# A change to a kernel

A Trainium2 kernel in raw Bass. Each change is traced through the code before it is run; then its result is given, and at the end why.

## The inputs

From the reference program:

~~~python
D_MODEL = 1024
BATCH = 1
SEQ = 256
DEPTH = 2
GRID_W = 64
CTX_LEN = 256
N_HEADS = 8
QK_NOPE = 64
QK_ROPE = 32
V_DIM = 64
Q_RANK = 384
KV_RANK = 256
QK_DIM = QK_NOPE + QK_ROPE
ROPE_BASE = 10000.0
Q_BLOCK = 128
CONV_WIDTH = 512
CONV_K = 3
FOURIER_GROUPS = 4
FOURIER_GROUP_CH = 128
FOURIER_WIDTH = FOURIER_GROUPS * FOURIER_GROUP_CH
N_EXPERTS = 32
TOP_K = 4
F_EXPERT = 256
F_SHARED = 256
ROUTED_SCALE = 2.5
N_BRANCHES = 3
EPS = 1e-6
KV_END = KV_RANK + QK_ROPE
Q_END = KV_END + Q_RANK
CB_END = Q_END + CONV_WIDTH
CC_END = CB_END + CONV_WIDTH
CX_END = CC_END + CONV_WIDTH
FOUR_END = CX_END + FOURIER_WIDTH
PROJ_WIDTH = FOUR_END + N_BRANCHES * D_MODEL
kernel_name = "hybrid_mla_conv_fourier_moe_dit"
_drawn_inputs = setup_inputs
def setup_inputs(seed: int = 0) -> dict:
    key = jax.random.key(seed)
    ks = jax.random.split(key, 29)
    f32 = jnp.float32
    def nrm(k, shape, scale):
        return jax.random.normal(k, shape, f32) * scale
    D, L = D_MODEL, DEPTH
    return {
        "x": nrm(ks[0], (BATCH, SEQ, D), 1.0),
        "c": nrm(ks[1], (BATCH, D), 1.0),
        "ctx": nrm(ks[2], (BATCH, CTX_LEN, D), 1.0),
        "c_ctx": nrm(ks[3], (D,), 1.0),
        "w_ada": nrm(ks[4], (L, D, 6 * D), 0.5 * D ** -0.5),
        "b_ada": nrm(ks[5], (L, 6 * D), 0.02),
        "g_pre_mix": 1.0 + nrm(ks[6], (L, D), 0.02),
        "g_post_mix": 1.0 + nrm(ks[7], (L, D), 0.02),
        "g_pre_ffn": 1.0 + nrm(ks[8], (L, D), 0.02),
        "g_post_ffn": 1.0 + nrm(ks[9], (L, D), 0.02),
        "w_in": nrm(ks[10], (L, D, PROJ_WIDTH), D ** -0.5),
        "b_gate": nrm(ks[11], (L, N_BRANCHES * D), 0.02),
        "g_q": 1.0 + nrm(ks[12], (L, Q_RANK), 0.02),
        "w_uq": nrm(ks[13], (L, Q_RANK, N_HEADS * QK_DIM), Q_RANK ** -0.5),
        "g_kv": 1.0 + nrm(ks[14], (L, KV_RANK), 0.02),
        "w_ukv": nrm(ks[15], (L, KV_RANK, N_HEADS * (QK_NOPE + V_DIM)), KV_RANK ** -0.5),
        "w_mla_out": nrm(ks[16], (L, N_HEADS * V_DIM, D), (N_HEADS * V_DIM) ** -0.5),
        "conv_w": nrm(ks[17], (L, CONV_K, CONV_WIDTH), CONV_K ** -0.5),
        "w_conv_out": nrm(ks[18], (L, CONV_WIDTH, D), CONV_WIDTH ** -0.5),
        "w_four_out": nrm(ks[19], (L, FOURIER_WIDTH, D), FOURIER_WIDTH ** -0.5),
        "w_out": nrm(ks[20], (L, D, D), D ** -0.5),
        "w_router": nrm(ks[21], (L, D, N_EXPERTS), D ** -0.5),
        "b_router": nrm(ks[22], (L, N_EXPERTS), 0.01),
        "w_gate_e": nrm(ks[23], (L, N_EXPERTS, D, F_EXPERT), D ** -0.5),
        "w_up_e": nrm(ks[24], (L, N_EXPERTS, D, F_EXPERT), D ** -0.5),
        "w_down_e": nrm(ks[25], (L, N_EXPERTS, F_EXPERT, D), F_EXPERT ** -0.5),
        "w_gate_s": nrm(ks[26], (L, D, F_SHARED), D ** -0.5),
        "w_up_s": nrm(ks[27], (L, D, F_SHARED), D ** -0.5),
        "w_down_s": nrm(ks[28], (L, F_SHARED, D), F_SHARED ** -0.5),
    }
def setup_inputs(seed=0):
    import zlib
    import numpy as np
    out = dict(_drawn_inputs(seed))
    spreads = {}
    factors = {'g_post_ffn': 4.169, 'b_gate': 3.202, 'g_q': 8.0, 'g_kv': 8.0}
    for name, (base, spread) in spreads.items():
        noise = np.random.default_rng([zlib.crc32(name.encode()), seed]).standard_normal(out[name].shape)
        drawn = base * np.exp(spread * noise) if base else spread * noise
        out[name] = __import__('jax').numpy.asarray(drawn.astype(out[name].dtype))
    for name, factor in factors.items():
        out[name] = (out[name] * factor).astype(out[name].dtype)
    return out
~~~

## The kernel

This version passes the check below. Parts that the changes do not touch are left out, as marked.

~~~python
import numpy as np
import concourse.bass as bass
from concourse import mybir
from concourse.alu_op_type import AluOpType as ALU
from contextlib import ExitStack
DM, DEPTH, GRID_W = 1024, 2, 64
H, NOPE, ROPE, VD = 8, 64, 32, 64
QK = NOPE + ROPE
QR, KVR = 384, 256
CONV = 512
FG, FC = 4, 128
NE, TOPK, FE = 32, 4, 256
ROUTED_SCALE, EPS = 2.5, 1e-6
ROPE_BASE = 10000.0
P = 128
KC = DM // P
NTILE = 4
SEQ = 256
# ... lines 19 to 22 left out
BANKS = 8
# ... lines 24 to 43 left out
class Groups:
    def __init__(self):
        self.at, self.count, self.emptied_at = {}, {"act": 0, "dve": 0}, []
        self.shift, self.bank_at = 0, {}
    def add(self, owner, *key):
        self.at[key] = len(self.emptied_at)
        self.bank_at[key] = (len(self.emptied_at) + self.shift) % BANKS
        self.count[owner] += 1
        self.emptied_at.append((owner, self.count[owner]))
# ... lines 53 to 87 left out
def plan():
    g = Groups()
    alternate = lambda k: "act" if k % 2 else "dve"
    for l in range(DEPTH):
        act = ACTIVE[l]
        def add(owner, *key):
            g.add(owner, l, *key)
# ... lines 95 to 100 stand in the diff
                    g.add("dve", "pick", 0)
        if l == 0:
            for k in range(KC):
                if k == 4:
                    g.add("dve", "ada", 3)
# ... lines 106 to 108 left out
        else:
            g.shift = -len(g.emptied_at) % BANKS
# ... lines 111 to 159 left out
        g.add("dve", l, "columns")
        g.add("dve", l, "rank")
        g.add("act", l, "sgu", 0, 0)
        g.add("dve", l, "table")
        g.add("dve", l, "turn")
# ... lines 165 to 173 stand in the diff
    ACT, AX = mybir.ActivationFunctionType, mybir.AxisListType.X
    G = plan()
    ctx = ExitStack()
    def sb(name, shape, dt=f32):
        return ctx.enter_context(nc.sbuf_tensor(name, shape, dt))
    def sb_over(name, shape, first, views):
        with ExitStack() as lent:
            if first:
                lent.enter_context(nc.sbuf_tensor(name + "_skip", [P, first], f32))
            under = [lent.enter_context(nc.sbuf_tensor(n, size, f32r)) for n, size in views]
        return (sb(name, shape), *under)
    def one(name):
        return ctx.enter_context(nc.semaphore(name))
    def by_layer(name):
        return [one(f"{name}_{l}") for l in range(DEPTH)]
    with ctx:
        xres = sb("xres", [P, NTILE, DM])
        hT, h_lo = sb_over("hT", [P, KC, NTILE * P], 0, [("h_lo", [P, KC, NTILE * P])])
# ... lines 192 to 232 left out
        pick_w = placed[:, 0:16].rearrange("p (t k) -> p t k", k=TOPK)
        pos = placed[:, 16:32].rearrange("p (t k) -> p t k", k=TOPK)
# ... lines 235 to 283 left out
        onehot = route[:, 384:896].rearrange("p (t k e) -> p t k e", t=NTILE, k=TOPK)
        tri = qkv[:, 0:256]
        column_of, rank_of = qkv[:, 256:256 + P], qkv[:, 384:384 + P]
        id_of = qkv[:, 704:720].rearrange("p (t k) -> p t k", k=TOPK)
        over = qkv[:, 720:724]
        sooner, is_at = (qkv[:, c:c + 64].rearrange("p (t k j) -> p t k j", t=NTILE, k=TOPK) for c in (728, 808))
        order_of = qkv[:, 792:808].rearrange("p (t k) -> p t k", k=TOPK)
        row_of_item_in = [w.rearrange("p a b -> p (a b)").rearrange("p (n c) -> p n c", c=P) for w in (m_lo[:, 4:8, :], m_lo[:, 2:4, :])]
        id_of_item = oT_lo[:, :, :].rearrange("p a b -> p (a b)").rearrange("p (n c) -> p n c", c=P)
        absent = qkv[:, 512:512 + P]
        oh_tmp = tmp2[:, 0, :].rearrange("p (t k e) -> p t k e", t=NTILE, k=TOPK)
# ... lines 295 to 298 left out
        dn_s = hT[:, 0:4, :].rearrange("p a b -> p (a b)").rearrange("p (k n) -> p k n", k=2)
# ... lines 300 to 308 left out
        xT = [oT_b[:, DM * j:DM * j + DM] for j in range(2)]
        x_hi = [oT_lo[:, 2 * j:2 * j + 2, :].rearrange("p a b -> p (a b)") for j in range(2)]
        x_lo = [h_lo[:, 4 + 2 * j:6 + 2 * j, :].rearrange("p a b -> p (a b)") for j in range(2)]
# ... lines 312 to 315 left out
        aT_e = [head[:, 1024 + 256 * j:1280 + 256 * j] for j in range(2)]
        y_e = [bT[:, 2 * j:2 * j + 2, :].rearrange("p a b -> p (a b)") for j in range(2)]
        y_hi = [bT_lo[:, 2 * j, :] for j in range(2)]
        y_lo = [bT_lo[:, 2 * j + 1, :] for j in range(2)]
        slot_token = [h_lo[:, 4, 256 * j:256 * j + 256] for j in range(2)]
        token_iota = qkv[:, 728:984]
# ... lines 322 to 327 stand in the diff
        ahead_up = early_acc[:, 2048:4096].rearrange("p (k n) -> p k n", k=KC)
        ahead_dn = [w.rearrange("p (k n) -> p k n", k=2) for w in
                    (xres[:, 2:4, :].rearrange("p t d -> p (t d)"), qkv[:, 2048:4096])]
        gu_lo = [ring_lo[:, u, :].rearrange("p (a k n) -> p a k n", a=2, k=KC) for u in range(UNROLL)]
        dn = [w.rearrange("p (k n) -> p k n", k=2) for w in
# ... lines 333 to 344 left out
        y_rows = nc.dram_tensor("y_rows_0", (P * ACTIVE[0] * TOPK, DM), f32, kind="Internal").ap()
        ps = ctx.enter_context(nc.psum_tensor("ps", [P, BANKS * 512], f32))
        psum_full = one("psum_full")
# ... lines 348 to 392 left out
        weights_placed, token_placed, mixed = one("weights_placed"), one("token_placed"), one("mixed")
# ... lines 394 to 396 left out
        xt_act, xt_dve = by_layer("xt_act"), by_layer("xt_dve")
# ... lines 398 to 404 left out
        def wait_full(eng, *key):
            eng.wait_ge(psum_full, G.at[key] + 1)
        def wait_emptied(eng, *key):
            owner, n = G.emptied_at[G.at[key]]
            eng.wait_ge(emptied[owner], n)
# ... lines 410 to 413 left out
        item_at, last_reader, loads, before = {}, [], [], []
# ... lines 415 to 564 left out
        def wait_combined(eng, l, t):
            if t == ON_POOL:
                eng.wait_ge(added_by_pool, 2 * TOPK)
# ... lines 568 to 575 left out
        def _(sp):
# ... lines 577 to 588 left out
            for l in range(DEPTH):
# ... lines 590 to 611 left out
                def load_gate_up(u, b, e, first=False):
                    if not first:
                        sp.wait_ge(gu_full[l], 4 * b + (u - 3 + off))
                    elif l:
                        if b < 0:
                            wait_full(sp, l, "sgu", 1, 1)
# ... lines 618 to 623 left out
                    else:
                        wait_full(sp, l, "sgu", 1, 1)
# ... lines 626 to 663 left out
                wait_emptied(sp, l, "items")
# ... lines 665 to 694 left out
        def _(pool):
# ... lines 696 to 713 left out
            for l in range(DEPTH):
# ... lines 715 to 777 left out
                wait_emptied(pool, l, "items")
# ... lines 779 to 811 left out
                seq = prologue(l)
# ... lines 813 to 822 left out
        def _(act_e):
# ... lines 824 to 838 left out
            for l in range(DEPTH):
                act = ACTIVE[l]
                n_tok = P * act
# ... lines 842 to 901 left out
                for k in range(KC):
                    nc.scalar.activation(h_hi_of[l][:, k, 0:n_tok], hT[:, k, 0:n_tok], ACT.Copy).then_inc(h_hi_ready[l], 1)
                def split_in(i):
                    if i < len(IN_TILES):
                        if i >= 2:
                            wait_full(act_e, l, *IN_TILES[i - 2])
                        nc.scalar.activation(in_hi(i), in_columns(act_e, l, i), ACT.Copy).then_inc(w_hi_ready[l], 1)
                def take_kv(t):
                    wait_full(act_e, l, "kv", t)
                    square(bank(l, "kv", t)[:, 0:KVR], 4 + t, KVR)
                    nc.scalar.activation(kvlat[:, t, :], bank(l, "kv", t)[:, 0:KV_END], ACT.Copy).then_inc(emptied["act"], 1)
                for t in range(act):
                    take_kv(t)
                for t in range(act):
# ... lines 916 to 919 left out
                    nc.scalar.activation(qlat[:, t, :], bank(l, "q", t)[:, 0:QR], ACT.Copy).then_inc(emptied["act"], 1)
# ... lines 921 to 943 left out
                for t in range(NTILE):
                    for j in range(2):
# ... lines 946 to 948 left out
                        nc.scalar.activation(vtok[:, t, 4 * j:4 * j + 4, :], src[:, :, NOPE:], ACT.Copy).then_inc(emptied["act"], 1)
                        take_sums("kvup", t, j)
                n = 0
                for f in range(FG):
                    for s in range(act // 2):
                        wait_full(act_e, l, "four1", f, s)
                        nc.scalar.activation(four_ab[n], bank(l, "four1", f, s), ACT.Copy).then_inc(emptied["act"], 1)
# ... lines 956 to 958 left out
                for kind, u in attention_steps(l):
                    h, s = units[u]
                    if kind == "T":
                        wait_full(act_e, l, "qT", h)
                        nc.scalar.activation(headT[0:QK, h % 2, 0, 0:n_tok], bank(l, "qT", h)[0:QK, 0:n_tok],
                                             ACT.Copy).then_inc(emptied["act"], 1)
# ... lines 965 to 974 left out
                    elif kind == "PT":
                        nk = 4 if s == 0 else 2
                        wait_full(act_e, l, "PT", h, s, 1)
                        nc.scalar.activation(probsT[:, u % 2, 0:nk, P:2 * P],
                                             bank(l, "PT", h, s, 1)[:, 0:P * nk].rearrange("p (k q) -> p k q", q=P),
                                             ACT.Copy).then_inc(emptied["act"], 1)
                    else:
                        take_sums("O", h, s)
                def split_gate(n):
                    if n < 3 * KC:
                        if n >= 2:
                            wait_full(act_e, l, "g", *divmod(n - 2, KC))
                        nc.scalar.activation(w_hi[:, n % 2, :, :], gate_columns(act_e, l, n), ACT.Copy).then_inc(w_hi_ready[l], 1)
# ... lines 988 to 990 left out
                def split_branch(n):
# ... lines 992 to 995 left out
                    nc.scalar.activation(v_hi[:, :, :], w, ACT.Copy).then_inc(v_hi_ready[l], 1)
# ... lines 997 to 1024 left out
                for j in range(2):
                    for k in range(KC):
                        wait_out_weights(act_e, l, j, k)
                        if j == 0:
                            act_e.wait_ge(merged[l], KC + k + 1)
                            nc.scalar.activation(h_hi_of[l][:, k, 0:n_tok], mT_of[l][:, k, 0:n_tok], ACT.Copy).then_inc(h_hi_ready[l], 1)
                        w, high, _ = out_weights(l, j, k)
                        nc.scalar.activation(high, w, ACT.Copy).then_inc(w_hi_ready[l], 1)
                wait_emptied(act_e, l, "y", 2, KC - 1)
                for t in range(act):
                    if t >= 2:
                        act_e.wait_ge(x_updated[l], t - 1)
                    for j in range(2):
                        wait_full(act_e, l, "out", t, j)
                        square(bank(l, "out", t, j), 12 + 2 * t + j, 512)
                        nc.scalar.activation(rows[:, t % 2, 512 * j:512 * j + 512], bank(l, "out", t, j), ACT.Copy)\
# ... lines 1041 to 1047 left out
                nc.scalar.activation(score_T[:, 0:n_tok], bank(l, "rt")[:, 0:n_tok], ACT.Copy).then_inc(emptied["act"], 1)
                for t in range(act):
                    for j in range(2):
                        wait_full(act_e, l, "hrow", t, j)
                        nc.scalar.activation(hrow[t][:, 512 * j:512 * j + 512], bank(l, "hrow", t, j), ACT.Copy)\
# ... lines 1053 to 1058 left out
                act_e.wait_ge(id_ready, NTILE * TOPK * l + 1)
                def split_pairs(u, b, n=None):
                    act_e.wait_ge(gu_loaded[0][u], 32 * b + 32)
                    for j in range(4):
# ... lines 1063 to 1067 left out
                        nc.scalar.activation(pair(e_hi, j), pair(gu[u], j), ACT.Copy).then_inc(e_hi_ready, 1)
                for f in range(2):
                    if l == 0 and f == 1:
                        wait_emptied(act_e, l, "items")
                        split_pairs(0, 0, 0)
                    wait_full(act_e, l, "sgu", f, 0)
                    nc.scalar.activation(silu_s[:, f, 0:n_tok], bank(l, "sgu", f, 0)[:, 0:n_tok], ACT.Silu).then_inc(emptied["act"], 1)
                wait_emptied(act_e, l, "items")
                more = nc.scalar.value_load(more_u[0:1, 0:1], min_val=0, max_val=4)
                half = wide[l] // 2
                fw = CAP[l] * 2
                off = AHEAD[l]
                def take_x(u, b, n=None):
                    act_e.wait_ge(xt_full[l], 4 * b + (u + 1 + off))
                    if n is None or n >= 2:
                        act_e.wait_ge(gu_full[l], 4 * b + (u - 1 + off))
# ... lines 1084 to 1090 stand in the diff
                        act_e.wait_ge(a_ready[l], 4 * b + (u - 1 + off))
                    nc.scalar.activation(silu_e[u % 2][:, 0:fw], ps[:, 512 * (u % 2):512 * (u % 2) + fw], ACT.Silu)\
                        .then_inc(silu_ready[l], 1)
                def take_y(u, b, n=None):
                    act_e.wait_ge(y_full[l], 4 * b + (u + 1 + off))
                    if l:
                        if n is None or n >= 2:
                            act_e.wait_ge(mixed, 4 * b + (u - 1 + off))
                        nc.scalar.activation(y_hi[u % 2], ps[:, Y_AT[1]:Y_AT[1] + 512], ACT.Copy).then_inc(y_act[l], 1)
# ... lines 1100 to 1102 left out
                    nc.scalar.activation(y_e[u % 2][:, 0:512], ps[:, Y_AT[0]:Y_AT[0] + 512], ACT.Copy).then_inc(y_act[l], 1)
                last = more + (BLOCKS - 1)
                if l == 0:
                    for n in range(UNROLL):
                        take_x(n, 0, n)
# ... lines 1108 to 1112 left out
                    with nc.scalar.Fori(1, more + BLOCKS) as b:
                        for u in range(UNROLL):
                            take_x(u, b)
# ... lines 1116 to 1120 left out
                else:
                    seq = prologue(l)
                    for n in range(len(seq)):
                        take_x(*seq[n], n)
                        if n >= 1:
                            silus(*seq[n - 1], n - 1)
                        if n >= 2:
                            take_y(*seq[n - 2], n - 2)
                    with nc.scalar.Fori(1, more + BLOCKS) as b:
                        for u in range(UNROLL):
                            take_x(u, b)
# ... lines 1132 to 1136 left out
                def move_out(t):
                    wait_acc(act_e, 0, t)
                    nc.scalar.activation(acc[:, t, :], acc_of_tile(t), ACT.Copy).then_inc(moved, 1)
# ... lines 1140 to 1163 left out
        def _(pe):
            opened = [0]
            def group(*key):
                n = G.at[key]
                assert n == opened[0]
                opened[0] += 1
                if n >= BANKS:
                    owner, count = G.emptied_at[n - BANKS]
                    pe.wait_ge(emptied[owner], count)
                return bank(*key)
            def arrived(*key):
                return wait_arrived(pe, *key)
            def chain(dst, pairs):
                for n, (a, b) in enumerate(pairs):
                    ins = nc.tensor.matmul(dst, a, b, start=n == 0, stop=n == len(pairs) - 1)
                return ins
            for l in range(DEPTH):
                act = ACTIVE[l]
                n_tok = P * act
                tile = lambda t: slice(P * t, P * t + P)
                def ada(a):
# ... lines 1185 to 1190 left out
                    ins.then_inc(psum_full, 1)
                def pick(a):
# ... lines 1193 to 1199 left out
                    if a % 2:
                        ins.then_inc(psum_full, 1)
                def sum_chunks(*key):
                    for lc, pair in chunks_after(l, *key):
# ... lines 1204 to 1208 left out
                        ins.then_inc(psum_full, 1)
# ... lines 1210 to 1216 left out
                def transpose_late(n, tiles):
# ... lines 1218 to 1227 left out
                    for k in range(KC):
                        cols = xn[:, tiles - 1, :].rearrange("p (q k) -> p k q", k=KC)[:, k, :]
                        nc.tensor.transpose(dst[k][:, tile(tiles - 1)], cols, ident[:, :]).then_inc(psum_full, 1)
                def transpose_h(n, tiles):
                    for k in range(KC):
# ... lines 1233 to 1242 left out
                        ins.then_inc(psum_full, 1)
                if l == 0:
                    pe.wait_ge(consts_loaded, 80)
                def transpose_half(name, t0):
                    pe.wait_ge(xn_ready[l], t0 + 2)
                    for j in range(4):
# ... lines 1249 to 1253 left out
                        ins.then_inc(psum_full, 1)
                def kv(t):
# ... lines 1256 to 1263 left out
                    ins.then_inc(psum_full, 1)
# ... lines 1265 to 1273 left out
                for t in range(act):
                    dst = group(l, "q", t)
                    w = arrived(l, "q")
                    chain(dst[:, 0:QR], [(hT[:, k, tile(t)], w[:, k, :]) for k in range(KC)]).then_inc(psum_full, 1)
# ... lines 1278 to 1280 left out
                for i, (name, f) in enumerate(IN_TILES):
# ... lines 1282 to 1293 left out
                    ins.then_inc(psum_full, 1)
                    sum_chunks(name, f)
                pe.wait_ge(lat_ready, l + 1)
                for c in range(2):
# ... lines 1298 to 1300 left out
                    ins.then_inc(psum_full, 1)
                for c in range(3):
# ... lines 1303 to 1305 left out
                    ins.then_inc(psum_full, 1)
                    sum_chunks("cqT", c)
                for t in range(NTILE):
                    for j in range(2):
# ... lines 1310 to 1312 left out
                        chain(dst, [(ckvT[:, c, tile(t)], w[:, c, 512 * j:512 * j + 512]) for c in range(2)]).then_inc(psum_full, 1)
                        sum_chunks("kvup", t, j)
                for t in range(act):
                    for j in range(2):
# ... lines 1317 to 1319 left out
                        chain(dst[:, 0:4 * QK], [(cqT[:, c, tile(t)], w[:, c, 4 * QK * j:4 * QK * (j + 1)]) for c in range(3)])\
                            .then_inc(psum_full, 1)
                pe.wait_ge(dft_loaded, 16 * (l + 1))
                for f in range(FG):
                    wait_emptied(pe, l, "f", f)
                    for s in range(act // 2):
# ... lines 1326 to 1329 left out
                        ins.then_inc(psum_full, 1)
                        sum_chunks("four1", f, s)
                for f in range(FG):
# ... lines 1333 to 1339 left out
                    ins.then_inc(psum_full, 1)
# ... lines 1341 to 1344 left out
                for kind, u in attention_steps(l):
                    h, s = units[u]
                    nk = 4 if s == 0 else 2
                    if kind == "T":
                        for name, rows_of_head, dim in (("kT", ktok, NTILE), ("qT", qtok, act)):
# ... lines 1350 to 1352 left out
                            ins.then_inc(psum_full, 1)
                    elif kind == "S":
# ... lines 1355 to 1357 left out
                        for t in range(2):
                            dst = group(l, "S", h, s, t)
                            nc.tensor.matmul(dst[:, 0:512 - k0], headT[0:QK, h % 2, 0, tile(2 * s + t)],
                                             headT[0:QK, h % 2, 1, k0:512], start=True, stop=True).then_inc(psum_full, 1)
                    elif kind == "PT":
                        for t in range(2):
# ... lines 1364 to 1367 left out
                            ins.then_inc(psum_full, 1)
                    else:
# ... lines 1370 to 1372 left out
                        for k in range(nk):
                            for i in range(2):
                                ins = nc.tensor.matmul(dst[i][VD * i:VD * i + VD, 0:SEQ], vtok[:, (NTILE - nk) + k, h - 1 + i, :],
                                                       probsT[:, i, k, :], start=k == 0, stop=k == nk - 1, skip_group_check=True)
                                if k == nk - 1:
                                    ins.then_inc(psum_full, 1)
# ... lines 1379 to 1381 left out
                for b in range(3):
                    for dc in range(KC):
# ... lines 1384 to 1391 left out
                        ins.then_inc(psum_full, 1)
# ... lines 1393 to 1401 left out
                        ins.then_inc(psum_full, 1)
                        sum_chunks("y", b, dc)
                for t in range(act):
                    for j in range(2):
# ... lines 1406 to 1416 left out
                        ins.then_inc(psum_full, 1)
                transpose_late(2, act)
                dst = group(l, "rt")
                for k in range(KC):
                    wait_emptied(pe, l, "h", 2, k)
                    g = NE * (k % 4)
                    ins = nc.tensor.matmul(dst[g:g + NE, 0:n_tok], wr[:, k, :], hT[:, k, 0:n_tok], start=k < 4, stop=k >= 4,
                                           skip_group_check=True)
                ins.then_inc(psum_full, 1)
                for t in range(act):
                    for j in range(2):
                        dst = group(l, "hrow", t, j)
                        for k in range(4):
                            ins = nc.tensor.transpose(dst[:, tile(k)], hT[:, 4 * j + k, tile(t)], ident[:, :])
                        ins.then_inc(psum_full, 1)
                    if t == 0:
                        dst = group(l, "score")
# ... lines 1434 to 1436 left out
                        ins.then_inc(psum_full, 1)
                def shared_in(f, a):
                    dst = group(l, "sgu", f, a)
                    pe.wait_ge(shared_loaded, 32 * (l + 1))
                    w = gu[1 if l else 3]
                    chain(dst[:, 0:n_tok], [(w[:, a, k, P * f:P * f + P], hT[:, k, 0:n_tok]) for k in range(KC)]).then_inc(psum_full, 1)
                ones, above = tri[:, 0:P], tri[:, P:2 * P]
                dst = group(l, "columns")
                pe.wait_ge(tri_loaded, 16 * (l + 1))
                nc.tensor.matmul(dst[:, 0:P], ones, above, start=True, stop=True).then_inc(psum_full, 1)
                dst = group(l, "rank")
                pe.wait_ge(mask_ready, l + 1)
                for t in range(act):
                    chain(dst[:, NE * t:NE * t + NE], [(ones, mask[:, a, :]) for a in range(t)] + [(above, mask[:, t, :])])
# ... lines 1451 to 1454 left out
                ins.then_inc(psum_full, 1)
                shared_in(0, 0)
                dst = group(l, "table")
                for n in range(act * TOPK):
                    pe.wait_ge(id_ready, NTILE * TOPK * l + n + 1)
                    ins = nc.tensor.matmul(dst[:, 0:P], id_of_item[:, n, :], row_of_item_in[l][:, n, :], start=n == 0, stop=n == act * TOPK - 1)
                ins.then_inc(psum_full, 1)
                dst = group(l, "turn")
                pe.wait_ge(needed_ready, l + 1)
                nc.tensor.matmul(dst[:, 0:1], above, needed, start=True, stop=True)
                nc.tensor.matmul(dst[:, 1:2], ones, needed, start=True, stop=True).then_inc(psum_full, 1)
                shared_in(0, 1)
                dst = group(l, "items")
                pe.wait_ge(turn_ready, l + 1)
                for a in range(2):
                    ins = nc.tensor.matmul(dst[0:1, MAX_ITEMS * a:MAX_ITEMS * (a + 1)], item_t[:, 2 + a:3 + a], turn,
# ... lines 1471 to 1485 stand in the diff
                def transpose_x(u, b, n=None):
                    pe.wait_ge(x_gathered[l][u], 16 * b + (16 + once_more(l, u)))
                    if n is None or n >= 1:
                        pe.wait_ge(xt_act[l], 4 * b + (u + off))
# ... lines 1490 to 1496 stand in the diff
                    o = 512 * (u % 2)
                    if not narrow:
                        pe.wait_ge(xt_dve[l], 4 * b + u + 1)
                        for k in range(KC):
                            if k % 2 == 0:
                                pe.wait_ge(e_lo_ready, 16 * b + (4 * u + k // 2 + 1))
                            hi, lo = x_hi[u % 2][:, tile(k)], x_lo[u % 2][:, tile(k)]
                            nc.tensor.matmul(ps[:, o:o + 512], hi, e_hi[:, :, k, :], start=k == 0, stop=False)
                            nc.tensor.matmul(ps[:, o:o + 512], hi, gu_lo[u][:, :, k, :], start=False, stop=False)
                            ins = nc.tensor.matmul(ps[:, o:o + 512], lo, e_hi[:, :, k, :], start=False, stop=k == KC - 1)
# ... lines 1507 to 1514 left out
                    pe.wait_ge(xt_act[l], 4 * b + (u + 1 + off))
                    x = xT[u % 2]
                    if early == 1:
                        for a, w in enumerate((ahead_gate, ahead_up)):
                            for k in range(KC):
                                xk = x[:, P * (k % 4) + 64 * (k // 4):P * (k % 4) + 64 * (k // 4) + 64]
                                for f in range(2):
                                    ins = nc.tensor.matmul(ps[64 * f:64 * f + 64, o + P * a:o + P * a + P], xk, w[:, k, P * f:P * f + P],
# ... lines 1523 to 1525 left out
                    for k in range(KC):
                        xk = x[:, P * (k % 4) + 64 * (k // 4):P * (k % 4) + 64 * (k // 4) + 64]
                        for f in range(2):
                            w = (gu_of[l][u] if early is None else gu[3])[:, :, k, P * f:P * f + P]
                            ins = nc.tensor.matmul(ps[64 * f:64 * f + 64, o:o + 256], xk, w, start=k == 0,
                                                   stop=k == KC - 1, skip_group_check=True)
                    ins.then_inc(gu_full[l], 1)
                def transpose_a(u, b, n=None):
# ... lines 1534 to 1539 left out
                    for f in range(1 if narrow else 2):
                        ins = nc.tensor.transpose(ps[:, c + P * f:c + P * f + P], a_e[u % 2][:, tile(f)], ident[:, :])
                    ins.then_inc(at_full[l], 1)
                def down(u, b, n=None):
# ... lines 1544 to 1554 left out
                    for f in range(2):
                        for c in range(2):
                            if not narrow:
                                ins = nc.tensor.matmul(ps[:, Y_AT[0] + 512 * c:Y_AT[0] + 512 * c + 512], aT_e[u % 2][:, tile(f)],
                                                       w[:, f, 512 * c:512 * c + 512], start=f == 0, stop=f == 1)
                            else:
                                ins = nc.tensor.matmul(ps[64 * c:64 * c + 64, Y_AT[1]:Y_AT[1] + 512], aT_e[u % 2][:, 64 * f:64 * f + 64],
# ... lines 1562 to 1578 left out
                            ins.then_inc(mixed, 1)
                def add_shared():
                    pe.wait_ge(sdn_loaded, 32)
                    for t in range(act):
                        for f in range(2):
                            for hf in range(2):
# ... lines 1585 to 1592 stand in the diff
                        gate_up(*seq[n - 1], early=n - 1 if off and n - 1 < EARLIEST else None)
                    if n >= 2 and narrow:
                        transpose_a(*seq[n - 2], n - 2)
                    if n >= 3:
                        mix(*seq[n - 3], n - 3)
                    if n >= 2:
                        down(*seq[n - 2], n - 2)
# ... lines 1600 to 1625 left out
                for t in range(act if l == 0 else 0):
# ... lines 1627 to 1629 left out
                    for hf in range(2):
                        ins = chain(acc_of_tile(t)[:, 512 * hf:512 * hf + 512],
# ... lines 1632 to 1634 left out
        def _(dve):
# ... lines 1636 to 1642 left out
            for l in range(DEPTH):
                act = ACTIVE[l]
                n_tok = P * act
# ... lines 1646 to 1756 left out
                def split_in(i):
                    if i < len(IN_TILES):
                        w = in_columns(dve, l, i)
                        dve.wait_ge(w_hi_ready[l], i + 1)
                        V.tensor_tensor(in_lo(l, i), w, in_hi(i).bitcast(f32), ALU.subtract).then_inc(w_lo_ready[l], 1)
# ... lines 1762 to 1801 left out
                for f in range(4):
# ... lines 1803 to 1816 left out
                    V.tensor_tensor(bT[:, f, 0:n_tok], bT[:, f, 0:n_tok], tmp2[:, f % 2, 0:n_tok], ALU.mult).then_inc(conv_ready[l], 1)
# ... lines 1818 to 1855 left out
                for f in range(FG):
# ... lines 1857 to 1859 left out
                    V.tensor_copy(fT[:, f, 0:n_tok], bank(l, "four2", f)[:, 0:n_tok]).then_inc(emptied["dve"], 1)
# ... lines 1861 to 1904 left out
                def split_branch(n):
# ... lines 1906 to 1908 left out
                    V.tensor_tensor(v_lo[:, :, :], w, v_hi[:, :, :].bitcast(f32), ALU.subtract).then_inc(v_lo_ready[l], 1)
                    if dc == 0:
                        for c in range(4):
                            dve.wait_ge(br_hi_ready[l], 4 * b + c + 1)
                            V.tensor_tensor((oT_lo, bT_lo, fT_lo)[b][:, c, 0:n_tok], (oT, bT, fT)[b][:, c, 0:n_tok],
                                            br_hi[:, c, 0:n_tok].bitcast(f32), ALU.subtract).then_inc(br_lo_ready[l], 1)
# ... lines 1915 to 1938 left out
                for j in range(2):
                    for k in range(KC):
# ... lines 1941 to 1947 left out
                        V.tensor_tensor(low, w, high.bitcast(f32), ALU.subtract).then_inc(w_lo_ready[l], 1)
# ... lines 1949 to 2011 left out
                V.tensor_tensor(row_of_item_in[l][:, 0:n_id, :], column_of.rearrange("p (a c) -> p a c", a=1).to_broadcast([P, n_id, P]),
                                columns.to_broadcast([P, n_id, P]), ALU.is_equal).then_inc(emptied["dve"], 1)
                each = lambda a, t: a[:, t, :].rearrange("p (k a) -> p k a", a=1).to_broadcast([P, TOPK, TOPK])
                all_of = lambda a, t: a[:, t, :].rearrange("p (a k) -> p a k", a=1).to_broadcast([P, TOPK, TOPK])
# ... lines 2016 to 2022 left out
                for n in range(n_id):
                    t, k = divmod(n, TOPK)
# ... lines 2025 to 2038 left out
                if l == 0:
                    for t in range(act):
                        ins = V.tensor_tensor(is_at[:, t], all_of(order_of, t),
                                              iota[:, 0:TOPK].rearrange("p (k a) -> p k a", a=1).to_broadcast([P, TOPK, TOPK]), ALU.is_equal)
# ... lines 2043 to 2053 left out
                def activate_shared(f):
                    wait_full(dve, l, "sgu", f, 1)
                    wait_emptied(dve, l, "sgu", f, 0)
                    V.tensor_tensor(act_s[:, f, 0:n_tok], bank(l, "sgu", f, 1)[:, 0:n_tok], silu_s[:, f, 0:n_tok], ALU.mult)\
                        .then_inc(emptied["dve"], 1)
                activate_shared(0)
                wait_full(dve, l, "items")
                V.tensor_scalar(item_col, bank(l, "items")[0:1, 0:MAX_ITEMS], float(P), None, ALU.add)
                V.tensor_copy(item_expert, bank(l, "items")[0:1, MAX_ITEMS:2 * MAX_ITEMS]).then_inc(emptied["dve"], 1)
                if l:
                    dve.wait_ge(rows_ready, 2)
                    for n in range(n_id):
                        t, k = divmod(n, TOPK)
                        ins = V.tensor_scalar(weight_of_item[:, n, :], rank_of, pos[:, t, k:k + 1], pick_w[:, t, k:k + 1],
                                              ALU.is_equal, ALU.mult)
                    ins.then_inc(weights_placed, 1)
                    V.tensor_scalar(token_of, row_g[l], half_id, 0.5, ALU.subtract, ALU.mult)
                    V.tensor_copy(token_iota[:, 0:P], column_of)
                    V.tensor_scalar(token_iota[:, P:2 * P], column_of, float(P), None, ALU.add)
                    V.tensor_scalar(weight_of[:, P:P + 1], iota[:, 0:1], 0.0, None, ALU.mult)
                def split_pairs(u, b):
# ... lines 2075 to 2094 stand in the diff
                        dve.wait_ge(y_full[l], 4 * b + (u - 1 + off))
                    c = A_AT[l]
                    V.tensor_copy(aT_e[u % 2][:, 0:fw], ps[:, c:c + fw]).then_inc(at_ready[l], 1)
                def activate(u, b, n=None):
                    dve.wait_ge(silu_ready[l], 4 * b + (u + 1 + off))
                    if n is None or n >= 2:
                        dve.wait_ge(at_full[l], 4 * b + (u - 1 + off))
                    o = 512 * (u % 2) + fw
                    if l:
                        at = n if n is not None else V.value_load(item_col[:, bass.ds(4 * b + (u + off), 1)], min_val=0, max_val=P)
                        V.scalar_tensor_tensor(a_e[u % 2][:, 0:fw], ps[:, o:o + fw], weight_of[:, bass.ds(at, 1)], silu_e[u % 2][:, 0:fw],
                                               ALU.mult, ALU.mult).then_inc(a_ready[l], 1)
                        return at
                    V.tensor_tensor(a_e[u % 2][:, 0:fw], ps[:, o:o + fw], silu_e[u % 2][:, 0:fw], ALU.mult).then_inc(a_ready[l], 1)
# ... lines 2109 to 2112 left out
                def take_y(u, b, n=None):
                    if l:
                        dve.wait_ge(y_act[l], 4 * b + (u + 1 + off))
                        V.tensor_tensor(y_lo[u % 2], ps[:, Y_AT[1]:Y_AT[1] + 512], y_hi[u % 2].bitcast(f32), ALU.subtract).then_inc(y_dve[l], 1)
                        return
                    dve.wait_ge(y_full[l], 4 * b + u + 1)
                    if n is None or n >= 2:
                        dve.wait_ge(y_stored[l][(u - 2) % 4], 16 * b + (16 if u >= 2 else 0))
                    V.tensor_copy(y_e[u % 2][:, 512:1024], ps[:, Y_AT[0] + 512:Y_AT[0] + 1024]).then_inc(y_dve[l], 1)
                last = more + (BLOCKS - 1)
                if l == 0:
# ... lines 2124 to 2130 stand in the diff
                            split_pairs(n, 0)
                            activate(n - 1, 0, n - 1)
                    with nc.vector.Fori(1, more + BLOCKS) as b:
                        for u in range(UNROLL):
                            take_aT((u - 2) % 4, b - (u < 2))
                            take_x(u, b)
# ... lines 2137 to 2141 left out
                else:
                    seq = prologue(l)
                    for n in range(len(seq)):
                        if n >= 2:
                            take_aT(*seq[n - 2], n - 2)
                        if n >= 1:
                            activate(*seq[n - 1], n - 1)
                        if n >= 2:
                            take_y(*seq[n - 2], n - 2)
                        if n >= 1:
                            place_tokens(*seq[n - 1], n - 1, n - 1)
# ... lines 2153 to 2166 left out
                def add_rows(t, rs, l=l):
                    for r in rs:
# ... lines 2169 to 2171 left out
                        if r < TOPK - 1:
# ... lines 2173 to 2201 left out
def shape_tables():
# ... lines 2203 to 2211 left out
    seq = (np.stack([np.cos(b), -np.sin(b)]) / np.sqrt(SEQ)).reshape(2, 2, P, SEQ).transpose(2, 0, 1, 3).reshape(P, 1024)
# ... lines 2213 to 2236 left out
    arrays, I, C = {}, {}, {}
    for group, into in (({n: inputs[n] for n in _INS}, I), (shape_tables(), C)):
# ... lines 2239 to 2246 left out
~~~

## The check

Each version is built for the chip and then run in the instruction-level simulator with its race detector on. The run must end, and the outputs must be finite and agree with the reference within bounds. A version can fail by a data race, a semaphore race, a deadlock, NaN or inf, wrong values, a read of memory that it has not written, or a refusal by the build. The simulator fills memory that was never written with NaN and refuses most reads of bytes that still belong to an earlier tile.

## Change 1, to the kernel above

~~~diff
--- before.py
+++ after.py
@@ -95,6 +95,7 @@
             for lc, pair in chunks_after(l, *key):
                 g.add("act", "sum", lc, pair[1])
         if l == 0:
+            g.shift = 4
             for a in range(3):
                 g.add("dve", "ada", a)
                 if a == 1:
@@ -165,9 +166,9 @@
         g.add("dve", l, "sgu", 0, 1)
         g.add("dve", l, "items")
         g.add("act", l, "sgu", 1, 0)
-        g.add("dve", l, "sgu", 1, 1)
         if l:
             g.add("dve", l, "weights")
+        g.add("dve", l, "sgu", 1, 1)
     return g
 def hybrid_layers(nc, I, C, out):
     f32, f32r, u32 = mybir.dt.float32, mybir.dt.float32r, mybir.dt.uint32
@@ -322,6 +323,7 @@
         token_of = head[:, 1536:1537 + P]
         weight_of = head[:, 1665:1666 + P]
         weight_of_item = oT_b[:, 1024:2048].rearrange("p (n c) -> p n c", c=P)
+        x_at = lambda l, n: 1536 if l and n in (0, 1) else X_AT[l]
         X_AT, A_AT, Y_AT = [1024, 1024], [2048, 1536], [3072, 1536]
         gu = [ring[:, u, :].rearrange("p (a k n) -> p a k n", a=2, k=KC) for u in range(UNROLL)]
         ahead_gate = ring[:, 2, 2048:4096].rearrange("p (k n) -> p k n", k=KC)
@@ -1084,7 +1086,7 @@
                     if l == 0:
                         nc.scalar.activation(x_hi[u % 2], ps[:, 1024:2048], ACT.Copy).then_inc(xt_act[l], 1)
                         return
-                    nc.scalar.activation(xT[u % 2][:, 0:512], ps[:, X_AT[1]:X_AT[1] + 512], ACT.Copy).then_inc(xt_act[l], 1)
+                    nc.scalar.activation(xT[u % 2][:, 0:512], ps[:, x_at(1, n):x_at(1, n) + 512], ACT.Copy).then_inc(xt_act[l], 1)
                 def silus(u, b, n=None):
                     act_e.wait_ge(gu_full[l], 4 * b + (u + 1 + off))
                     if n is None or n >= 2:
@@ -1471,15 +1473,8 @@
                                            start=True, stop=True)
                 ins.then_inc(psum_full, 1)
                 shared_in(1, 0)
-                shared_in(1, 1)
-                if l:
-                    dst = group(l, "weights")
-                    pe.wait_ge(weights_placed, 1)
-                    chain(dst[:, 0:P], [(weight_of_item[:, n, :], row_of_item_in[l][:, n, :].bitcast(f32)) for n in range(act * TOPK)])\
-                        .then_inc(psum_full, 1)
-                    wait_emptied(pe, l, "weights")
-                wait_emptied(pe, l, "sgu", 1, 0)
-                wait_emptied(pe, l, "sgu", 1, 1)
+                wait_emptied(pe, l, "sgu", 0, 0)
+                wait_emptied(pe, l, "items")
                 more = nc.tensor.value_load(more_u[0:1, 0:1], min_val=0, max_val=4)
                 narrow = CAP[l] < P
                 off = AHEAD[l]
@@ -1490,7 +1485,7 @@
                         if not narrow:
                             pe.wait_ge(xt_dve[l], 4 * b + u)
                     for k in range(wide[l] // P):
-                        c = X_AT[l] + P * k
+                        c = x_at(l, n) + P * k
                         ins = nc.tensor.transpose(ps[:, c:c + P], xg[u][:, tile(k)], ident[:, :])
                     ins.then_inc(xt_full[l], 1)
                 def gate_up(u, b, early=None):
@@ -1585,8 +1580,26 @@
                                 nc.tensor.matmul(sum_of_tile(t)[:, 512 * hf:512 * hf + 512], act_s[:, f, tile(t)],
                                                  dn_s[:, f, 512 * hf:512 * hf + 512], start=False, stop=f == 1, skip_group_check=True)
                 seq = prologue(l)
+                if l:
+                    dst = group(l, "weights")
+                    pe.wait_ge(weights_placed, 1)
+                    chain(dst[:, 0:P], [(weight_of_item[:, n, :], row_of_item_in[l][:, n, :].bitcast(f32)) for n in range(act * TOPK)])\
+                        .then_inc(psum_full, 1)
+                dst = group(l, "sgu", 1, 1)
+                w = gu[1 if l else 3]
+                late_first = [4, 5, 6, 7, 0, 1, 2, 3]
+                for i, k in enumerate(late_first):
+                    if i == 4:
+                        transpose_x(*seq[0], 0)
+                    ins = nc.tensor.matmul(dst[:, 0:n_tok], w[:, 1, k, P:2 * P], hT[:, k, 0:n_tok], start=i == 0, stop=i == KC - 1)
+                ins.then_inc(psum_full, 1)
                 for n in range(len(seq)):
-                    transpose_x(*seq[n], n)
+                    if n == 1:
+                        wait_emptied(pe, l, "sgu", 1, 0)
+                    if n == 2:
+                        wait_emptied(pe, l, "sgu", 1, 1)
+                    if n >= 1:
+                        transpose_x(*seq[n], n)
                     if n >= 2 and not narrow:
                         transpose_a(*seq[n - 2], n - 2)
                     if n >= 1:
@@ -2075,20 +2088,21 @@
                     for j in range(4):
                         dve.wait_ge(e_hi_ready, 16 * b + (4 * u + j + 1))
                         V.tensor_tensor(pair(gu_lo[u], j), pair(gu[u], j), pair(e_hi, j).bitcast(f32), ALU.subtract).then_inc(e_lo_ready, 1)
+                def take_x(u, b, n=None):
+                    dve.wait_ge(xt_act[l], 4 * b + u + 1)
+                    V.tensor_tensor(x_lo[u % 2], ps[:, 1024:2048], x_hi[u % 2].bitcast(f32), ALU.subtract).then_inc(xt_dve[l], 1)
                 if l == 0:
                     split_pairs(0, 0)
-                activate_shared(1)
-                if l:
+                    take_x(0, 0, 0)
+                else:
                     wait_full(dve, l, "weights")
                     V.tensor_copy(weight_of[:, 0:P], bank(l, "weights")[:, 0:P]).then_inc(emptied["dve"], 1)
                     wait_emptied(dve, l, "weights")
+                activate_shared(1)
                 wait_emptied(dve, l, "items")
                 off = AHEAD[l]
                 more = V.value_load(more_u[0:1, 0:1], min_val=0, max_val=4)
                 fw = CAP[l] * 2
-                def take_x(u, b, n=None):
-                    dve.wait_ge(xt_act[l], 4 * b + u + 1)
-                    V.tensor_tensor(x_lo[u % 2], ps[:, 1024:2048], x_hi[u % 2].bitcast(f32), ALU.subtract).then_inc(xt_dve[l], 1)
                 def take_aT(u, b, n=None):
                     dve.wait_ge(at_full[l], 4 * b + (u + 1 + off))
                     if n is None or n >= 2:
@@ -2124,7 +2138,8 @@
                     for n in range(UNROLL):
                         if n >= 2:
                             take_aT(n - 2, 0, n - 2)
-                        take_x(n, 0, n)
+                        if n >= 1:
+                            take_x(n, 0, n)
                         if n >= 3:
                             take_y(n - 3, 0, n - 3)
                         if n >= 1:
~~~

### Trace

1. Hunks in order.
- `plan`: `g.shift = 4` for layer 0 moves every layer 0 group by four banks.
- `plan`: in layer 1 `"weights"` now comes before `"sgu", 1, 1`.
- `x_at`: new, gives column 1536 (bank 3) for layer 1 trips 0 and 1, otherwise `X_AT[l]` = 1024.
- ACT `take_x` and PE `transpose_x` use `x_at`.
- PE: `shared_in(1, 1)` and the weights group move down. Waits on emptied `weights`, `sgu 1 0` and `sgu 1 1` go, and waits on emptied `sgu 0 0` and `items` come.
- PE prologue: weights chain, then `sgu 1 1` in k order 4..7, 0..3 with `transpose_x(*seq[0], 0)` in the middle. Emptied waits stand at n = 1 and n = 2.
- DVE: `take_x` is defined earlier and `take_x(0, 0, 0)` precedes `activate_shared(1)`. In layer 1 the weights copy precedes it.
- DVE loop: `take_x` only for n >= 1.

2. Order of groups. PE asserts `n == opened[0]`. Layer 0 plan tail: items, sgu10, sgu11. PE: items, `shared_in(1, 0)`, `group(l, "sgu", 1, 1)`. Layer 1 plan: items, sgu10, weights, sgu11, and PE opens the same. DVE's emptied increments in layer 1 run items, weights, sgu11, matching the counts that `add` gives. These agree.

3. Which bank does each tail group of layer 1 hold? The total is hidden, so the absolute bank rests on lines left out, but relative banks are fixed: with sgu11 in bank b, weights b-1, sgu10 b-2, items b-3, sgu01 b-4, turn b-5, table b-6, sgu00 b-7, rank b-8. A wait on sgu00 before bank 3 is used gives b = 2: sgu10 in 0, weights in 1, sgu11 in 2, items in 7. Trips 0 and 1 then put x in bank 3, clear of the open sgu11. The constants fit one another.

4. Layer 0 by the same rule: sgu11 = b, sgu10 = b-1, items = b-2, sgu00 = b-6, rank = b-7. With b = 7: sgu10 in 6, items 5, sgu01 4, turn 3, table 2, sgu00 1, rank 0. x uses 1024:2048, banks 2 and 3. Table and turn are emptied by DVE before items, so both banks are free. `gate_up` of trip 0 writes bank 0 after the n == 1 wait on sgu10; that of trip 1 writes bank 1 after the n == 2 wait on sgu11. The shift of 4 would be what brings this about; the count that proves it is left out.

5. Does the changed shift break the crossing into layer 1? `g.shift = -len(g.emptied_at) % BANKS` is set again, so layer 1 starts at bank 0 as before. Within a layer, group n and n-8 share a bank. Layer 0's last groups are all emptied before PE passes n == 2, since `wait_emptied(pe, l, "sgu", 1, 1)` follows all earlier DVE work and the sgu10 wait covers ACT. No stale group crosses.

6. Open accumulation and `has_written`. The Trainium skill's page on PSUM says that a first matmul clears bits over the whole bank for the quadrants written. Transposes in the middle of sgu11 go to banks 2, 3 (layer 0) or 3 (layer 1); sgu11 lies in 7 or 2. Its partial sum stays. The eight k values 4,5,6,7,0,1,2,3 occur once each, with start at i = 0 and stop at i = 7, so the sum is complete.

7. Is hT overwritten while sgu11 still reads it? `sb_over("hT", ..., 0, [("h_lo", ...)])` puts `h_lo` on hT's bytes. `x_lo[0]` is `h_lo[:, 4:6]`, that is hT chunks 4 and 5. DVE now writes it from `take_x(0, 0, 0)`, possibly before sgu11 ends. PE reads chunks 4 to 7 at i = 0..3, and `transpose_x` comes at i = 4. Its `xt_full` increment sits on a later PE instruction; the skill's tensor engine page says matmuls start and complete in program order. ACT waits for `xt_full`, DVE for `xt_act`. Chunks 4 and 5 are therefore read before the write. `x_lo[1]` (chunks 6, 7) follows transpose 1, after all of sgu11. `dn_s` covers chunks 0..3; the printed SP waits name `wait_full(sp, l, "sgu", 1, 1)`, and that key follows the new position.

8. Other early writes. `x_hi[0]` lies in `oT_lo`, shared with `id_of_item`, whose reader is the table group, earlier on PE. In layer 1 `xT[1]` is `oT_b[:, 1024:2048]`, the bytes of `weight_of_item`; PE runs the weights chain before any x transpose, so ACT's write comes after the read. Could `silu_s`, now read by DVE after x is taken, lie under `x_hi[0]`? It is written for f = 0 while `id_of_item` may be live, which speaks against it. Its definition is left out, as is that of `silu_e`.

9. Reuse of bank 3 in layer 1. Trip 1: `transpose_x` waits `xt_act` >= 1, so x of trip 0 has been read. Trip 2: x goes to 1024 after sgu11 is emptied. `transpose_a(*seq[0])` writes bank 3 at 1536, and comes after `gate_up(*seq[1])`, which waits `xt_act` >= 2, so trip 1's x has been read. ACT uses `x_at(1, n)` with the same n. In the Fori n is None, giving 1024 on both engines. Bank 2 at trip 2 does not meet bank 3.

10. Bank 1 in layer 1 holds weights. `gate_up` of trip 1 comes at n = 2, after sgu11 is emptied, and DVE copies weights before `activate_shared(1)`. Trip 0 goes to bank 0 if its u is even; `prologue` and `AHEAD` are left out, though two `ahead_dn` buffers point to an offset of 2.

11. Deadlock? Layer 0: DVE in `take_x(0, 0, 0)` waits for ACT's `take_x`, which waits for `xt_full` 1; PE needs items and sgu00 emptied plus `x_gathered`. Before that ACT needs sgu10 full, the items wait and, in `split_pairs`, `gu_loaded`. PE's wait at n = 1 on sgu10 is met by ACT; at n = 2 on sgu11 by DVE after `take_x`, whose sources are done. `split_pairs(0, 0)` needs `e_hi_ready`, given before ACT reaches sgu10. The pool's printed wait is emptied `items`, not sgu11; the gather lines are left out. Layer 1: DVE increments `weights_placed` before waiting for weights, so PE moves on. No cycle appears.

12. Counts. `xt_dve` in layer 0 still rises once per trip: trip 0 early, trips 1..3 in the loop. `emptied["dve"]` keeps the plan's order. `add_shared` needs `act_s`; as far as printed it can run only after the n == 2 wait. `x_at` names `X_AT` before its assignment, but a lambda resolves it at the call.

13. Weighing. No fault follows from the printed lines. The riskiest new access is DVE's early write of `x_lo[0]` over hT chunks 4 and 5, closed by `late_first = [4, 5, 6, 7, 0, 1, 2, 3]` with the transpose at i == 4. What remains is the hidden group count and the hidden places of `silu_s` and `silu_e`, where a race would show. The forecast is a pass.

Verdict before the run: it passes the check (chance of passing: 77 in 100).

### Result

The version failed with a data race.

~~~text
PsumBankConflict: PSUM bank conflict (core 0): PE WRITE(ps) and the earlier DVE READ(ps) both use PSUM bank 1, partitions 0-31, and nothing orders them: the earlier instruction is DVE instruction #1468 and engine PE is only synchronized with DVE instructions through #1463.
Prior Instruction I-11977 : DVE TensorCopy wait:S[psum_full]>=446 out=[dt.float32@head_set+1665:[[2048, 128], [1, 128]]] in=[dt.float32@ps_set+512:[[4096, 128], [1, 128]]]  update:S[emptied_by_dve]++1
Current Instruction I-8627 :  PE Matmult wait:S[xt_act_1]>=1 out=[dt.float32@ps_set+512:[[4096, 64], [1, 256]]] in=[dt.float32@ring_set+12288:[[16384, 128], [2048, 2], [1, 128]], dt.float32@oT_b_set+1024:[[2048, 128], [1, 64]]] start_tensor_calc=True stop_tensor_calc=False tile_size=(128, 64) tile_position=(0, 0) 
~~~

## Trying a fix

The write is the first layer 1 `gate_up`: its wait `xt_act_1` >= 1 equals `4 * b + (u + 1 + off)`, and its operand `oT_b` + 1024 is `xT[1]`, so `u` is odd and `o` is 512, bank 1. The prior read is DVE #1468, copying `weights` from `ps` + 512 to `weight_of`. PE knows DVE only through #1463. Change 1 removed `wait_emptied(pe, l, "weights")`. At n = 1 PE waits for `sgu 1 0`, which ACT empties, and the wait on DVE's `sgu 1 1` comes only at n = 2, after this `gate_up`. Step 10 assumed an even `u` here. PE must see `weights` emptied before that `gate_up`. Waiting at n = 1 in layer 1 supplies this, leaving `sgu 1 1` late. The next trip uses bank 0, already covered by the wait for `sgu 1 0`.

~~~diff
--- before.py
+++ after.py
@@ -1597,4 +1597,6 @@
                     if n == 1:
                         wait_emptied(pe, l, "sgu", 1, 0)
+                        if l:
+                            wait_emptied(pe, l, "weights")
                     if n == 2:
                         wait_emptied(pe, l, "sgu", 1, 1)
~~~

The wait covers DVE's copy, the last reader of bank 1, before PE writes there. It adds no increment and changes no count. DVE needs only the completed weights chain for it, which precedes the loop on PE, so no cycle arises. The remaining risk is a second race hidden by the first: ACT may write `silu_e[1]` before DVE finishes `activate_shared(1)`, and the places of `silu_e` and `silu_s` are left out. A pass is the likelier end. Chance of passing: 84 in 100.

The patched version passed the check.

The run confirms the added wait: with it every trip passed the check, `silu_e` and `silu_s` included (the patched version was not run on a chip). It cures the fault. It keeps the late `sgu 1 1`, and gives up only the overlap of DVE's copy with PE from n = 1 on. That the next trip uses bank 0 rests on `prologue`, which is left out. The printed lines show no second place to mend.

## Why change 1 failed

The Trainium skill's PSUM page decides the case: two engines that use one bank and quadrant must be ordered. `weights_placed` is raised five instructions before the copy, so it could not order the copy. Before the change, `wait_emptied(pe, l, "weights")` stood ahead of the prologue. On a chip the page reports collision errors and wrong reads, and a matmul landing first would overwrite the weights.

The trace in hindsight. Step 10 went wrong. It placed the weights in bank 1, then wrote "Trip 0 goes to bank 0 if its u is even" and took an offset of 2 from the two `ahead_dn` buffers. Nothing printed proves that offset. The step checked only trip 1 against the weights bank.

The printed code showed the exposure: the diff removes the wait on `weights`, the n == 1 wait names only `sgu 1 0`, owned by ACT, and `gate_up(*seq[n - 1], ...)` chooses bank 0 or 1 by parity. With odd `u` no wait covers the copy. Step 13 dropped that condition and claimed no fault.

Step 3's relative banks agree with the message, as does its bank 1 for the weights. Step 8 rightly ordered the write to `xT[1]` after the weights chain, but that protects PE's operand, not DVE's later read of its result. Step 8's doubt about `silu_s` and `silu_e` did not come true in the patched version's run.

To carry over. When a wait for a drained PSUM group is removed or moved, check the first later write into that bank on every trip, with both parities of the slot index, and find a wait that orders that write after the read that drains the group; a wait on another engine's drain covers it only if that drain is itself ordered after the read.
